# A change to a kernel

A Trainium2 kernel in Tile for eight cores. Each change is traced through the code before it is run; then its result is given, and at the end why.

## The inputs

From the reference program:

~~~python
D_MODEL = 1024
BATCH = 1
SEQ = 1024
DEPTH = 1
N_META = 16
HEAD_DIM = 64
CONV_WIDTH = D_MODEL // 4
CONV_HEADS = CONV_WIDTH // HEAD_DIM
CONV_K = 3
POOL_WIDTH = D_MODEL // 4
POOL_WINDOWS = (2, 4, 8, 16)
N_POOL_GROUPS = len(POOL_WINDOWS)
PG = POOL_WIDTH // N_POOL_GROUPS
ATTN_WIDTH = D_MODEL // 2
ATTN_HEADS = ATTN_WIDTH // HEAD_DIM
MIX_WIDTH = CONV_WIDTH + POOL_WIDTH + ATTN_WIDTH
IN_WIDTH = 3 * CONV_WIDTH + POOL_WIDTH + 3 * ATTN_WIDTH
D_FF = 4 * D_MODEL
Q_BLOCK = 128
EPS = 1e-6
SPLITS = (CONV_WIDTH, 2 * CONV_WIDTH, 3 * CONV_WIDTH,
          3 * CONV_WIDTH + POOL_WIDTH,
          3 * CONV_WIDTH + POOL_WIDTH + ATTN_WIDTH,
          3 * CONV_WIDTH + POOL_WIDTH + 2 * ATTN_WIDTH)
kernel_name = "hybrid_conv_pool_stickbreak_trunk"
_drawn_inputs = setup_float32
def setup_float32(seed: int = 0) -> dict:
    key = jax.random.key(0)
    ks = jax.random.split(key, 12)
    f32 = jnp.float32
    nrm = lambda k, s: jax.random.normal(k, s, f32)
    return {
        "x": nrm(ks[0], (BATCH, SEQ, D_MODEL)),
        "meta_tokens": nrm(ks[1], (N_META, D_MODEL)),
        "g_mix": 1.0 + 0.02 * nrm(ks[2], (DEPTH, D_MODEL)),
        "w_in": nrm(ks[3], (DEPTH, D_MODEL, IN_WIDTH)) * D_MODEL ** -0.5,
        "w_conv": nrm(ks[4], (DEPTH, CONV_K, CONV_WIDTH)) * CONV_K ** -0.5,
        "w_pool": nrm(ks[5], (DEPTH, N_POOL_GROUPS, PG, PG)) * PG ** -0.5,
        "pool_scale": 1.0 + 0.02 * nrm(ks[6], (DEPTH, POOL_WIDTH)),
        "w_out": nrm(ks[7], (DEPTH, MIX_WIDTH, D_MODEL)) * MIX_WIDTH ** -0.5,
        "g_mlp": 1.0 + 0.02 * nrm(ks[8], (DEPTH, D_MODEL)),
        "w_up": nrm(ks[9], (DEPTH, D_MODEL, D_FF)) * D_MODEL ** -0.5,
        "w_down": nrm(ks[10], (DEPTH, D_FF, D_MODEL)) * D_FF ** -0.5,
        "g_final": 1.0 + 0.02 * nrm(ks[11], (D_MODEL,)),
    }
def setup_float32(seed=0):
    import zlib
    import numpy as np
    out = dict(_drawn_inputs(seed))
    spreads = {}
    factors = {'meta_tokens': 2.744,
     'g_mix': 2.988,
     'pool_scale': 31.506,
     'g_mlp': 13.403,
     'g_final': 7.973}
    for name, (base, spread) in spreads.items():
        noise = np.random.default_rng([zlib.crc32(name.encode()), seed]).standard_normal(out[name].shape)
        drawn = base * np.exp(spread * noise) if base else spread * noise
        out[name] = __import__('jax').numpy.asarray(drawn.astype(out[name].dtype))
    for name, factor in factors.items():
        out[name] = (out[name] * factor).astype(out[name].dtype)
    return out
def setup_inputs():
    return {k: jnp.asarray(v).astype(jnp.bfloat16) for k, v in setup_float32(0).items()}
~~~

## The kernel

This version passes the check below.

~~~python
from contextlib import ExitStack
import numpy as np
import concourse.bass as bass
from concourse import mybir
from concourse.libnrt import PhysicalAddress, logical_to_physical_core_id
from concourse.masks import make_identity
from concourse.replica_groups import get_dma_mask_from_physical
F32 = mybir.dt.float32
BF = mybir.dt.bfloat16
AF = mybir.ActivationFunctionType
ALU = mybir.AluOpType
ET = mybir.EngineType
EPS = 1e-6
GROUP = [list(range(8))]
def input_shard_spec():
    return {
        "w_up": (None, None, "hbm"),
        "w_down": (None, None, "hbm"),
        "w_out": (None, None, "hbm"),
    }
def target(arm, rank):
    logical = arm.logical - arm.logical % 8 + rank
    phys = logical_to_physical_core_id(logical, arm.node_id_4)
    mask = get_dma_mask_from_physical(arm.pa.phys, phys)
    return PhysicalAddress.from_phys(phys, node_id=arm.node_id_4), mask
def pieces_of(m):
    n = -(-(16 + 128 * m) // 512)
    base, extra = divmod(m, n)
    sizes = [base + (1 if j >= n - extra else 0) for j in range(n)]
    cuts, at = [], 0
    for s in sizes:
        cuts.append((at, at + s))
        at += s
    return cuts
def kernel(tc, ins, outs):
    nc = tc.nc
    x, meta, w_in = ins["x"], ins["meta_tokens"], ins["w_in"]
    w_up, w_down, w_out = ins["w_up"], ins["w_down"], ins["w_out"]
    out = outs[0]
    V, S, G, T, Y = nc.vector, nc.scalar, nc.gpsimd, nc.tensor, nc.sync
    pid = Y.partition_id()
    par = Y.snap(pid % 2)
    opar = Y.snap(1 - par)
    pair = Y.snap(pid // 2)
    pid_t = T.partition_id()
    win = T.snap((pid_t // 2) * 1024)
    coef = np.zeros((2, 128, 5), np.float32)
    for p in range(2):
        for half in range(2):
            w = (2, 4, 8, 16)[2 * p + half]
            for c, j in enumerate((0, 1, 2, 4, 8)):
                coef[p, 64 * half : 64 * half + 64, c] = (1.0 / w if j < w else 0.0) - (j == 0)
    coef_d = nc.inline_tensor(coef.reshape(256, 5))
    es = ExitStack()
    sb = es.enter_context(tc.sbuf_pool(name="sb", bufs=1))
    ring2 = es.enter_context(tc.sbuf_pool(name="ring2", bufs=2))
    ring3 = es.enter_context(tc.sbuf_pool(name="ring3", bufs=3))
    xpool = es.enter_context(tc.sbuf_pool(name="xp", bufs=5))
    xT = sb.tile([128, 9, 8, 128], BF, name="xT")
    yr = [sb.tile([128, 8, 64], BF, name=f"yr{t}") for t in range(2)]
    ycp_o = sb.tile([128, 2, 2, 128], BF, name="ycp_o")
    hT_o = [sb.tile([128, 4, 128], BF, name=f"hT_o{t}") for t in range(2)]
    hs_o = sb.tile([128, 2], F32, name="hs_o")
    mT_o = [[sb.tile([128, 8, 128], BF, name=f"mT_o{t}{i}") for i in range(2)] for t in range(2)]
    og = [sb.tile([128, 8, 257], mybir.dt.int32, name=f"og{t}") for t in range(2)]
    with es, tc.collective(
        replica_groups=GROUP,
        shared_outs=[
            xT[:, 5:9], yr[0][:], yr[1][:], ycp_o[:], hT_o[0][:], hT_o[1][:], hs_o[:],
            *[m[:] for mt in mT_o for m in mt], og[0][:], og[1][:],
        ],
        sems=13,
    ) as cc, tc.manual_schedule():
        S_X, S_A2A, S_YCP, S_H, S_HS, S_M, S_G = 0, 1, 3, 4, 6, 7, 11
        def pair_send(dst, src, sem):
            for arm in tc.SwitchCoreId([ET.Pool]):
                pa, mask = target(arm, (arm.logical % 8) ^ 1)
                cc.remote_dma(
                    dst, src, remote_sem=cc.sems[sem], pid=pa.pnc, routing_id=pa.rid, dma_engine_mask=mask
                )
                cc.wait_inc(cc.sems[sem], bin(mask).count("1"), acquire=[dst])
        recent = []
        def load(dst, src, paced=True):
            i = Y.dma_start(out=dst, in_=src)
            if paced and len(recent) >= 3:
                tc.add_manual_dep(
                    i.ins, recent[-3].ins.name,
                    mybir.DependencyInfo(mybir.DependencyClass.Sync, mybir.DependencyReason.DATA),
                    reason="pace",
                )
            recent.append(i)
            return i
        ident = sb.tile([128, 128], BF, name="ident")
        make_identity(nc, ident[:])
        xm = sb.tile([16, 1024], BF, name="xm")
        xo = sb.tile([128, 2, 512], BF, name="xo")
        xq = x[0].rearrange("(t q p) d -> q p t d", t=2, p=128)
        own = xpool.tile([128, 1024], BF, name="xt")
        load(own[:], xq[bass.ds(pair, 1), :, 1, :].rearrange("o p d -> (o p) d"), False)
        load(
            xo[:, 1, :], xq[bass.ds(pair, 1), :, 1, bass.ds(par * 512, 512)].rearrange("o p d -> (o p) d"), False
        )
        load(xm[:], meta[:, :], False)
        xts = []
        def load_x(i):
            t_ = xpool.tile([128, 1024], BF, name="xt")
            load(t_[:], x[0, 128 * i : 128 * i + 128, :], False)
            xts.append(t_)
        load_x(0)
        prow = sb.tile([16, 128], BF, name="prow")
        load(prow[0:8, :], ins["g_mix"][0].rearrange("(a b) -> a b", b=128), False)
        load(
            prow[8:12, :], ins["g_mlp"][0].rearrange("(a b) -> a b", b=128)[bass.ds(par * 4, 4), :], False
        )
        load(prow[12:13, :], ins["pool_scale"][:, bass.ds(par * 128, 128)], False)
        load(prow[13:16, :], ins["w_conv"][0, :, bass.ds(par * 128, 128)], False)
        load_x(1)
        w_ina = w_in[0].rearrange("(a p) n -> p a n", p=128)
        wqkv = sb.tile([128, 8, 192], BF, name="wqkv")
        for c in (1, 0, 2):
            load(wqkv[:, :, 64 * c : 64 * c + 64], w_ina[:, :, bass.ds(pid * 64 + (1024 + 512 * c), 64)], False)
        load_x(2)
        load_x(3)
        wcp = [ring2.tile([128, 4, 512], BF, name="wcp") for _ in range(2)]
        for c in (2, 1, 0, 3):
            for h in range(2):
                load(
                    wcp[h][:, :, 128 * c : 128 * c + 128],
                    w_ina[:, 4 * h : 4 * h + 4, bass.ds(par * 128 + 256 * c, 128)],
                )
        cf = sb.tile([128, 5], F32, name="cf")
        load(cf[:], coef_d[:][bass.ds(par * 128, 128), :])
        wblk = sb.tile([128, 128], BF, name="wblk")
        V.memset(wblk[:], 0.0)
        for g in range(2):
            load(
                wblk[64 * g : 64 * g + 64, 64 * g : 64 * g + 64],
                ins["w_pool"][0].rearrange("g c d -> (g c) d")[bass.ds(par * 128 + 64 * g, 64), :],
            )
        load(xo[:, 0, :], xq[bass.ds(pair, 1), :, 0, bass.ds(par * 512, 512)].rearrange("o p d -> (o p) d"))
        wo = sb.tile([128, 8, 512], BF, name="wo")
        wor = w_out[0]
        for k, row in enumerate((par * 128, par * 128 + 256, opar * 128, opar * 128 + 256)):
            load(wo[:, k, :], wor[bass.ds(row, 128), :])
        for h in range(2):
            load(
                wo[:, 4 + 2 * h : 6 + 2 * h, :],
                wor[512 + 256 * h : 768 + 256 * h, :].rearrange("(a p) n -> p a n", p=128),
            )
        gf = sb.tile([128, 512], BF, name="gf")
        load(gf[:], ins["g_final"][bass.ds(par * 512, 512)].partition_broadcast(128))
        wu = [sb.tile([128, 8, 512], BF, name=f"wu{i}") for i in range(4)]
        w_upa = w_up[0].rearrange("(a p) n -> p a n", p=128)
        for i in range(4):
            for half, p_ in ((0, par), (1, opar)):
                for q in range(2):
                    load(
                        wu[i][:, 4 * half + 2 * q : 4 * half + 2 * q + 2, :],
                        w_upa[:, bass.ds(p_ * 4 + 2 * q, 2), 512 * i : 512 * i + 512],
                    )
        w_dna = w_down[0].rearrange("(a p) n -> p a n", p=128)
        wd = []
        def load_wd(i, tile_):
            p_ = par if i < 4 else opar
            for q in range(2):
                load(
                    tile_[:, 1024 * q : 1024 * q + 1024].rearrange("p (a n) -> p a n", a=2),
                    w_dna[:, bass.ds(p_ * 16 + (4 * (i % 4) + 2 * q), 2), :],
                )
            wd.append(tile_)
        for i in range(4):
            load_wd(i, sb.tile([128, 2048], BF, name=f"wd{i}"))
        mask = sb.tile([128, 128], BF, name="mask")
        G.memset(mask[:], 0.0)
        G.affine_select(
            out=mask[:], in_=mask[:], pattern=[[-1, 128]], compare_op=ALU.is_gt, fill=-30000.0, base=0,
            channel_multiplier=1,
        )
        mhalf = sb.tile([128, 8], F32, name="mhalf")
        G.memset(mhalf[:], -0.5)
        VV = sb.tile([128, 9, 64], BF, name="VV")
        G.memset(VV[:, 0, :], 0.0)
        NB = 3
        aa = [sb.tile([128, 9 * 128], BF, name=f"aa{i}") for i in range(NB)]
        for a_ in aa:
            G.memset(a_[:, 16:128], 0.0)
        mm = es.enter_context(tc.psum_pool(name="mm", bufs=3))
        pt = es.enter_context(tc.psum_pool(name="pt", bufs=2))
        pz = es.enter_context(tc.psum_pool(name="pz", bufs=2))
        pv = es.enter_context(tc.psum_pool(name="pv", bufs=1))
        ss = sb.tile([128, 6], F32, name="ss")
        rs = sb.tile([128, 6], F32, name="rs")
        def stat(i, src, n):
            junk = ring2.tile([128, 1024], BF, name="xn")
            S.activation(junk[0:n, :], src[0:n, :], AF.Square, accum_out=ss[0:n, i : i + 1])
            V.tensor_scalar(rs[0:n, i : i + 1], ss[0:n, i : i + 1], 1.0 / 1024, EPS, ALU.mult, ALU.add)
            G.tensor_tensor(rs[0:n, i : i + 1], rs[0:n, i : i + 1], mhalf[0:n, 0:1], ALU.pow)
        xgs = sb.tile([128, 4, 128], BF, name="xgs")
        stat(5, own, 128)
        stat(0, xm, 16)
        stat(1, xts[0], 128)
        xn = ring2.tile([128, 1024], BF, name="xn")
        V.tensor_scalar(xn[:, 0:512], xo[:, 1, :], rs[:, 5:6], None, ALU.mult)
        tp = pt.tile([128, 8, 128], BF, name="tp")
        for k in range(4):
            T.transpose(tp[:, k, :], xn[:, 128 * k : 128 * k + 128], ident[:])
        V.tensor_copy(xgs[:], tp[:, 0:4, :])
        inc = cc.remote_dma_broadcast_einops(
            xT[:, 5:9].rearrange("p j (h k) t -> p (j h) (k t)", h=2), xgs[:].rearrange("p k t -> p (k t)"),
            remote_sem=cc.sems[S_X], repeat="R p f -> S p R f",
        )
        cc.wait_inc(cc.sems[S_X], inc, acquire=[xT[:, 5:9]])
        def norm_tile(i):
            n = 16 if i == 0 else 128
            src = xm if i == 0 else xts[i - 1]
            xn = ring2.tile([128, 1024], BF, name="xn")
            V.tensor_scalar(xn[0:n, :], src[0:n, :], rs[0:n, i : i + 1], None, ALU.mult)
            tp = pt.tile([128, 8, 128], BF, name="tp")
            for k in range(8):
                T.transpose(tp[:, k, 0:n], xn[0:n, 128 * k : 128 * k + 128], ident[0:n, 0:n])
            V.tensor_copy(xT[:, i, :, 128 - n : 128], tp[:, :, 0:n])
        norm_tile(0)
        norm_tile(1)
        pc_p = pt.tile([128, 16], BF, name="tp")
        T.transpose(pc_p[:], prow[:], ident[0:16, 0:16])
        pc = sb.tile([128, 16], F32, name="pc")
        V.tensor_copy(pc[:], pc_p[:])
        stat(2, xts[1], 128)
        norm_tile(2)
        for k in range(8):
            V.tensor_scalar(wqkv[:, k, :], wqkv[:, k, :], pc[:, k : k + 1], None, ALU.mult)
        QT = sb.tile([64, 1024], BF, name="QT")
        KT = sb.tile([64, 1040], BF, name="KT")
        def project(t0, nt):
            if t0 == 0:
                kp = mm.tile([128, 512], F32, name="mm")
                for k in range(8):
                    T.matmul(
                        kp[0:64, 0:16], lhsT=wqkv[:, k, 64:128], rhs=xT[:, 0, k, 112:128],
                        start=(k == 0), stop=(k == 7),
                    )
                S.copy(KT[:, 0:16], kp[0:64, 0:16])
            n = 128 * nt
            qk = mm.tile([128, 512], F32, name="mm")
            for k in range(8):
                T.matmul(
                    qk[:, 0:n].rearrange("p (t n) -> p t n", t=nt), lhsT=wqkv[:, k, 0:128],
                    rhs=xT[:, 1 + t0 : 1 + t0 + nt, k, :], start=(k == 0), stop=(k == 7),
                )
            S.copy(QT[:, 128 * t0 : 128 * t0 + n], qk[0:64, 0:n])
            V.tensor_copy(KT[:, 16 + 128 * t0 : 16 + 128 * t0 + n], qk[64:128, 0:n])
            vp = mm.tile([128, 512], F32, name="mm")
            if t0 == 0:
                for k in range(8):
                    T.matmul(
                        vp[0:16, 256:320], lhsT=xT[:, 0, k, 112:128], rhs=wqkv[:, k, 128:192],
                        start=(k == 0), stop=(k == 7),
                    )
            for t in range(nt):
                for k in range(8):
                    T.matmul(
                        vp[:, 64 * t : 64 * t + 64], lhsT=xT[:, 1 + t0 + t, k, :], rhs=wqkv[:, k, 128:192],
                        start=(k == 0), stop=(k == 7),
                    )
            if t0 == 0:
                S.copy(VV[0:16, 0, :], vp[0:16, 256:320])
            S.copy(VV[:, 1 + t0 : 1 + t0 + nt, :].rearrange("p a b -> p (a b)"), vp[:, 0 : 64 * nt])
        ysrc = [sb.tile([128, 8, 64], BF, name=f"ysrc{t}") for t in range(2)]
        blocks = {}
        pieces = []
        for i in range(8):
            for b0, b1 in reversed(pieces_of(i + 1)):
                pieces.append((i, b0, b1))
        def stage_a(s):
            i, b0, b1 = pieces[s]
            diag = b1 == i + 1
            k0 = 0 if b0 == 0 else 16 + 128 * b0
            k1 = 16 + 128 * b1
            n = k1 - k0
            if diag:
                P_ = ring2.tile([128, 1041], F32, name="P")
                blocks[i] = P_
                V.memset(P_[:, k1 : k1 + 1], 1.0)
            P_ = blocks[i]
            a_ = aa[i % NB]
            z = pz.tile([128, 512], F32, name="z")
            if diag:
                T.matmul(
                    z[:, n - 128 : n], lhsT=ident[:], rhs=mask[:], start=True, stop=False, skip_group_check=True
                )
            T.matmul(
                z[:, 0:n], lhsT=QT[:, 128 * i : 128 * i + 128], rhs=KT[:, k0:k1], start=not diag, stop=True,
                skip_group_check=True,
            )
            p_ = ring2.tile([128, 512], F32, name="p")
            S.activation(p_[:, 0:n], z[:, 0:n], AF.Sigmoid, scale=-0.125)
            V.tensor_tensor_scan(
                P_[:, k0:k1][:, ::-1], p_[:, 0:n][:, ::-1], p_[:, 0:n][:, ::-1],
                1.0 if diag else P_[:, k1 : k1 + 1], ALU.mult, ALU.bypass,
            )
            if b0 == 0:
                G.tensor_tensor(a_[:, 0:16], P_[:, 1:17], P_[:, 0:16], ALU.subtract)
            kk = 16 + 128 * b0
            G.tensor_tensor(
                a_[:, 128 + 128 * b0 : 128 + 128 * b1], P_[:, kk + 1 : k1 + 1], P_[:, kk:k1], ALU.subtract
            )
        aTs = {}
        yvs = {}
        def stage_b(s):
            i, b0, b1 = pieces[s]
            lo = 0 if b0 == 0 else b0 + 1
            nb = b1 + 1 - lo
            tp = pt.tile([128, 8, 128], BF, name="tp")
            for b in range(nb):
                T.transpose(tp[:, b, :], aa[i % NB][:, 128 * (lo + b) : 128 * (lo + b) + 128], ident[:])
            aT = ring3.tile([128, 5, 128], BF, name="aT")
            S.copy(aT[:, 0:nb, :], tp[:, 0:nb, :])
            aTs[s] = aT
        def stage_c(s):
            i, b0, b1 = pieces[s]
            lo = 0 if b0 == 0 else b0 + 1
            nb = b1 + 1 - lo
            diag = b1 == i + 1
            if diag:
                yvs[i] = pv.tile([128, 64], F32, name="av")
            for b in reversed(range(nb)):
                T.matmul(
                    yvs[i][:], lhsT=aTs[s][:, b, :], rhs=VV[:, lo + b, :], start=(diag and b == nb - 1),
                    stop=(lo + b == 0),
                )
            if lo == 0:
                s0 = 2 * (i % 4)
                V.tensor_copy(
                    ysrc[i // 4][:, s0 : s0 + 2, :], yvs[i][:].unsqueeze(1).broadcast_to([128, 2, 64])
                )
        def send_y(t):
            inc = cc.remote_dma_broadcast_einops(
                yr[t][:], ysrc[t][:], remote_sem=cc.sems[S_A2A + t], rearrange="R p S f -> S p R f"
            )
            cc.wait_inc(cc.sems[S_A2A + t], inc, acquire=[yr[t][:]])
        dg = sb.tile([128, 3, 128], BF, name="dg")
        pw = sb.tile([128, 5, 128], BF, name="pw")
        ycp = sb.tile([128, 2, 2, 128], BF, name="ycp")
        cx = sb.tile([128, 2, 144], F32, name="cx")
        cs = sb.tile([128, 2, 144], BF, name="cs")
        cb = sb.tile([128, 2, 128], F32, name="cb")
        pin = sb.tile([128, 2, 144], BF, name="pin")
        xf = xT[:].rearrange("p j k t -> p (j k t)")
        def conv_weights():
            for j in range(3):
                G.tensor_scalar(dg[:, j, :], ident[:], pc[:, 13 + j : 14 + j], 1.0, ALU.mult, ALU.mult)
            for j in range(5):
                G.tensor_scalar(pw[:, j, :], wblk[:], cf[:, j : j + 1], 1.0, ALU.mult, ALU.mult)
        def scale_wcp(c):
            for k in range(8):
                w_ = wcp[k // 4][:, k % 4, 128 * c : 128 * c + 128]
                V.tensor_scalar(w_, w_, pc[:, k : k + 1], None, ALU.mult)
        def cproj(c):
            ps_ = mm.tile([128, 512], F32, name="mm")
            for k in range(8):
                w_ = wcp[k // 4][:, k % 4, 128 * c : 128 * c + 128]
                for t in range(2):
                    T.matmul(
                        ps_[:, 144 * t + 16 : 144 * t + 144], lhsT=w_,
                        rhs=xf[:, bass.ds(win + (1024 * (1 + 4 * t) + 128 * k), 128)],
                        start=(k == 0 and t == 0), stop=(k == 7), skip_group_check=True,
                    )
                    T.matmul(
                        ps_[:, 144 * t : 144 * t + 16], lhsT=w_,
                        rhs=xf[:, bass.ds(win + (1024 * 4 * t + 128 * k + 112), 16)],
                        start=False, stop=(k == 7), skip_group_check=True,
                    )
            return ps_[:, 0:288].rearrange("p (t n) -> p t n", t=2)
        def conv_a():
            S.copy(cx[:], cproj(2))
        def conv_b():
            V.tensor_mul(cs[:], cproj(1), cx[:])
        def conv_c():
            S.copy(cb[:], cproj(0)[:, :, 16:144])
        def conv_d():
            S.copy(pin[:], cproj(3))
        def conv_e():
            cvp = mm.tile([128, 512], F32, name="mm")
            cv = cvp[:, 0:256].rearrange("p (t n) -> p t n", t=2)
            for j in range(3):
                T.matmul(cv, lhsT=dg[:, j, :], rhs=cs[:, :, 14 + j : 14 + j + 128], start=(j == 0), stop=(j == 2))
            V.tensor_mul(ycp[:, 0, :, :], cv, cb[:])
            plp = mm.tile([128, 512], F32, name="mm")
            pl = plp[:, 0:256].rearrange("p (t n) -> p t n", t=2)
            for j in range(16):
                cat = 0 if j == 0 else 1 if j == 1 else 2 if j < 4 else 3 if j < 8 else 4
                T.matmul(pl, lhsT=pw[:, cat, :], rhs=pin[:, :, 16 - j : 144 - j], start=(j == 0), stop=(j == 15))
            V.tensor_scalar(ycp[:, 1, :, :], pl, pc[:, 12:13], None, ALU.mult)
        h32 = sb.tile([128, 2, 512], F32, name="h32")
        hs = sb.tile([128, 2], F32, name="hs")
        hTm = [sb.tile([128, 4, 128], BF, name=f"hTm{t}") for t in range(2)]
        def hx(t):
            hp = mm.tile([128, 512], F32, name="mm")
            for k in range(4):
                src = ycp if k < 2 else ycp_o
                T.matmul(
                    hp[:], lhsT=src[:, k % 2, t, :], rhs=wo[:, k, :], start=(k == 0), stop=(k == 3)
                )
            V.tensor_add(h32[:, t, :], hp[:], xo[:, t, :])
        yTs = {}
        def y_transpose(t):
            tp = pt.tile([128, 8, 128], BF, name="tp")
            for c in range(4):
                T.transpose(tp[:, c, :], yr[t][:, 2 * c : 2 * c + 2, :].rearrange("p a b -> p (a b)"), ident[:])
            yT = ring2.tile([128, 512], BF, name="hb")
            V.tensor_copy(yT[:], tp[:, 0:4, :].rearrange("p a b -> p (a b)"))
            yTs[t] = yT
        hbs = {}
        def h_attn(t):
            hp = mm.tile([128, 512], F32, name="mm")
            for c in range(4):
                T.matmul(
                    hp[:], lhsT=yTs[t][:, 128 * c : 128 * c + 128], rhs=wo[:, 4 + c, :],
                    start=(c == 0), stop=(c == 3),
                )
            hb = ring2.tile([128, 512], BF, name="hb")
            V.tensor_add(hb[:], hp[:], h32[:, t, :])
            V.tensor_add(h32[:, t, :], hp[:], h32[:, t, :])
            hbs[t] = hb
        def h_transpose(t):
            tp = pt.tile([128, 8, 128], BF, name="tp")
            for k in range(4):
                T.transpose(tp[:, k, :], hbs[t][:, 128 * k : 128 * k + 128], ident[:])
            for k in range(4):
                V.tensor_scalar(hTm[t][:, k, :], tp[:, k, :], pc[:, 8 + k : 9 + k], None, ALU.mult)
            pair_send(hT_o[t][:], hTm[t][:], S_H + t)
            junk = ring2.tile([128, 512], BF, name="hb")
            S.activation(junk[:], h32[:, t, :], AF.Square, accum_out=hs[:, t : t + 1])
        mT = [[sb.tile([128, 8, 128], BF, name=f"mT{t}{i}") for i in range(2)] for t in range(2)]
        def mlp_up(t, g):
            ups = [mm.tile([128, 512], F32, name="mm") for _ in range(2)]
            for half in range(2):
                for j in range(2):
                    for kk in range(4 * half, 4 * half + 4):
                        src = hTm[t] if half == 0 else hT_o[t]
                        for f in range(4):
                            T.matmul(
                                ups[j][:, 128 * f : 128 * f + 128],
                                lhsT=wu[2 * g + j][:, kk, 128 * f : 128 * f + 128], rhs=src[:, kk % 4, :],
                                start=(kk == 0 and f == 0), stop=(kk == 7), skip_group_check=True,
                            )
            for j in range(2):
                rl = ring2.tile([128, 512], F32, name="p")
                S.activation(rl[:], ups[j][:], AF.Relu)
                V.tensor_mul(
                    mT[t][g][:, 4 * j : 4 * j + 4, :].rearrange("p a b -> p (a b)"), rl[:], rl[:]
                )
            pair_send(mT_o[t][g][:], mT[t][g][:], S_M + 2 * t + g)
        r2 = sb.tile([128, 2], F32, name="r2")
        def mlp_down(t):
            dp = mm.tile([128, 512], F32, name="mm")
            for k in range(32):
                src = mT[t][k // 8] if k < 16 else mT_o[t][(k - 16) // 8]
                T.matmul(
                    dp[:], lhsT=src[:, k % 8, :], rhs=wd[k // 4][:, 512 * (k % 4) : 512 * (k % 4) + 512],
                    start=(k == 0), stop=(k == 31),
                )
            h2 = ring2.tile([128, 512], F32, name="p")
            V.scalar_tensor_tensor(h2[:], dp[:], r2[:, t : t + 1], h32[:, t, :], ALU.mult, ALU.add)
            og_s = ring2.tile([128, 257], mybir.dt.int32, name="og_s")
            junk = ring2.tile([128, 512], BF, name="hb")
            S.activation(junk[:], h2[:], AF.Square, accum_out=og_s[:, 256:257].bitcast(F32))
            V.tensor_mul(og_s[:, 0:256].bitcast(BF), h2[:], gf[:])
            inc = cc.remote_dma_broadcast_einops(
                og[t][:], og_s[:], remote_sem=cc.sems[S_G + t], repeat="R p f -> S p R f"
            )
            cc.wait_inc(cc.sems[S_G + t], inc, acquire=[og[t][:]])
        def finish(t):
            st = sb.tile([128, 4], F32, name=f"st{t}")
            stv = og[t][:, :, 256:257].rearrange("p (a b) f -> p a b f", b=2).bitcast(F32)
            V.tensor_add(st[:].unsqueeze(2), stv[:, :, 0, :], stv[:, :, 1, :])
            V.tensor_scalar(st[:], st[:], 1.0 / 1024, EPS, ALU.mult, ALU.add)
            G.tensor_tensor(st[:], st[:], mhalf[:, 0:4], ALU.pow)
            for q in range(4):
                fin = xpool.tile([128, 1024], BF, name="xt")
                for hf in range(2):
                    src = og[t][:, 2 * q + hf, 0:256].bitcast(BF)
                    if hf == 0:
                        V.tensor_scalar(fin[:, 512 * hf : 512 * hf + 512], src, st[:, q : q + 1], None, ALU.mult)
                    else:
                        S.activation(fin[:, 512 * hf : 512 * hf + 512], src, AF.Copy, scale=st[:, q : q + 1])
                Y.dma_start(out=out[0, 512 * t + 128 * q : 512 * t + 128 * q + 128, :], in_=fin[:])
        project(0, 2)
        stat(3, xts[2], 128)
        norm_tile(3)
        stat(4, xts[3], 128)
        norm_tile(4)
        stage_a(0)
        stage_a(1)
        project(2, 2)
        conv_weights()
        stage_a(2)
        stage_b(0)
        stage_a(3)
        stage_b(1)
        stage_c(0)
        project(4, 4)
        stage_a(4)
        stage_b(2)
        stage_c(1)
        stage_a(5)
        stage_b(3)
        stage_c(2)
        scale_wcp(2)
        stage_a(6)
        conv_a()
        stage_b(4)
        stage_c(3)
        stage_a(7)
        scale_wcp(1)
        conv_b()
        stage_b(5)
        stage_c(4)
        stage_a(8)
        send_y(0)
        scale_wcp(0)
        conv_c()
        stage_b(6)
        stage_c(5)
        stage_a(9)
        scale_wcp(3)
        conv_d()
        stage_b(7)
        stage_c(6)
        stage_a(10)
        conv_e()
        stage_b(8)
        stage_c(7)
        stage_a(11)
        pair_send(ycp_o[:], ycp[:], S_YCP)
        y_transpose(0)
        stage_b(9)
        stage_c(8)
        stage_a(12)
        stage_b(10)
        stage_c(9)
        stage_a(13)
        hx(0)
        h_attn(0)
        stage_b(11)
        stage_c(10)
        for i in (4, 5):
            load_wd(i, ring2.tile([128, 1041], F32, name="P")[:].bitcast(BF))
        hx(1)
        stage_b(12)
        stage_c(11)
        h_transpose(0)
        stage_b(13)
        stage_c(12)
        stage_c(13)
        send_y(1)
        for i in (6, 7):
            load_wd(i, ring2.tile([128, 4, 512], BF, name="wcp")[:].rearrange("p a n -> p (a n)"))
        mlp_up(0, 0)
        y_transpose(1)
        h_attn(1)
        h_transpose(1)
        mlp_up(0, 1)
        pair_send(hs_o[:], hs[:], S_HS)
        mlp_up(1, 0)
        mlp_up(1, 1)
        V.tensor_add(r2[:], hs[:], hs_o[:])
        V.tensor_scalar(r2[:], r2[:], 1.0 / 1024, EPS, ALU.mult, ALU.add)
        V.reciprocal(r2[:], r2[:])
        mlp_down(0)
        finish(0)
        mlp_down(1)
        finish(1)
~~~

## The check

Each version is built for the chip and then run in the instruction-level simulator with its race detector on. The run must end, and the outputs must be finite and agree with the reference within bounds. A version can fail by a data race, a semaphore race, a deadlock, NaN or inf, wrong values, a read of memory that it has not written, or a refusal by the build. The simulator fills memory that was never written with NaN and refuses most reads of bytes that still belong to an earlier tile. Tile gives a tile its slot at its first write; tiles of one tag take their slots in the order in which the code first writes them, while other ready work may be reordered; a deadlock over slots is found when the kernel is built.

## Change 1, to the kernel above

~~~diff
--- before.py
+++ after.py
@@ -17,6 +17,11 @@
         "w_up": (None, None, "hbm"),
         "w_down": (None, None, "hbm"),
         "w_out": (None, None, "hbm"),
+        "g_mlp": (None, "hbm"),
+        "pool_scale": (None, "hbm"),
+        "w_conv": (None, None, "hbm"),
+        "w_pool": (None, "hbm", None, None),
+        "g_final": ("hbm",),
     }
 def target(arm, rank):
     logical = arm.logical - arm.logical % 8 + rank
@@ -90,9 +95,30 @@
                 )
             recent.append(i)
             return i
+        warm = sb.tile([1, 1], F32, name="warm")
+        V.memset(warm[:], 0.0)
+        xts = []
+        def load_x(i):
+            t_ = xpool.tile([128, 1024], BF, name="xt")
+            load(t_[:], x[0, 128 * i : 128 * i + 128, :], False)
+            xts.append(t_)
+        load_x(0)
+        S.activation(warm[:], warm[:], AF.Sigmoid)
+        prow = sb.tile([20, 128], BF, name="prow")
+        wblk = sb.tile([128, 128], BF, name="wblk")
+        V.memset(wblk[:], 0.0)
+        gf = sb.tile([128, 512], BF, name="gf")
+        xm = sb.tile([16, 1024], BF, name="xm")
+        for dst, src in (
+            (prow[0:8, :], ins["g_mix"][0].rearrange("(a b) -> a b", b=128)),
+            (prow[8:12, :], ins["g_mlp"][0].rearrange("(a b) -> a b", b=128)),
+            (prow[12:13, :], ins["pool_scale"][:, :]),
+            (prow[13:16, :], ins["w_conv"][0]),
+            (xm[:], meta[:, :]),
+        ):
+            S.dma_start(out=dst, in_=src)
         ident = sb.tile([128, 128], BF, name="ident")
         make_identity(nc, ident[:])
-        xm = sb.tile([16, 1024], BF, name="xm")
         xo = sb.tile([128, 2, 512], BF, name="xo")
         xq = x[0].rearrange("(t q p) d -> q p t d", t=2, p=128)
         own = xpool.tile([128, 1024], BF, name="xt")
@@ -100,20 +126,7 @@
         load(
             xo[:, 1, :], xq[bass.ds(pair, 1), :, 1, bass.ds(par * 512, 512)].rearrange("o p d -> (o p) d"), False
         )
-        load(xm[:], meta[:, :], False)
-        xts = []
-        def load_x(i):
-            t_ = xpool.tile([128, 1024], BF, name="xt")
-            load(t_[:], x[0, 128 * i : 128 * i + 128, :], False)
-            xts.append(t_)
-        load_x(0)
-        prow = sb.tile([16, 128], BF, name="prow")
-        load(prow[0:8, :], ins["g_mix"][0].rearrange("(a b) -> a b", b=128), False)
-        load(
-            prow[8:12, :], ins["g_mlp"][0].rearrange("(a b) -> a b", b=128)[bass.ds(par * 4, 4), :], False
-        )
-        load(prow[12:13, :], ins["pool_scale"][:, bass.ds(par * 128, 128)], False)
-        load(prow[13:16, :], ins["w_conv"][0, :, bass.ds(par * 128, 128)], False)
+        load(prow[16:20, :], ins["g_mix"][0].rearrange("(a b) -> a b", b=128)[bass.ds(par * 4, 4), :], False)
         load_x(1)
         w_ina = w_in[0].rearrange("(a p) n -> p a n", p=128)
         wqkv = sb.tile([128, 8, 192], BF, name="wqkv")
@@ -130,12 +143,9 @@
                 )
         cf = sb.tile([128, 5], F32, name="cf")
         load(cf[:], coef_d[:][bass.ds(par * 128, 128), :])
-        wblk = sb.tile([128, 128], BF, name="wblk")
-        V.memset(wblk[:], 0.0)
         for g in range(2):
             load(
-                wblk[64 * g : 64 * g + 64, 64 * g : 64 * g + 64],
-                ins["w_pool"][0].rearrange("g c d -> (g c) d")[bass.ds(par * 128 + 64 * g, 64), :],
+                wblk[64 * g : 64 * g + 64, 64 * g : 64 * g + 64], ins["w_pool"][0, g],
             )
         load(xo[:, 0, :], xq[bass.ds(pair, 1), :, 0, bass.ds(par * 512, 512)].rearrange("o p d -> (o p) d"))
         wo = sb.tile([128, 8, 512], BF, name="wo")
@@ -147,8 +157,7 @@
                 wo[:, 4 + 2 * h : 6 + 2 * h, :],
                 wor[512 + 256 * h : 768 + 256 * h, :].rearrange("(a p) n -> p a n", p=128),
             )
-        gf = sb.tile([128, 512], BF, name="gf")
-        load(gf[:], ins["g_final"][bass.ds(par * 512, 512)].partition_broadcast(128))
+        load(gf[:], ins["g_final"][0:512].partition_broadcast(128))
         wu = [sb.tile([128, 8, 512], BF, name=f"wu{i}") for i in range(4)]
         w_upa = w_up[0].rearrange("(a p) n -> p a n", p=128)
         for i in range(4):
@@ -190,45 +199,45 @@
         pv = es.enter_context(tc.psum_pool(name="pv", bufs=1))
         ss = sb.tile([128, 6], F32, name="ss")
         rs = sb.tile([128, 6], F32, name="rs")
-        def stat(i, src, n):
+        srcs = [xm, *xts, own]
+        def stat(i):
+            n = 16 if i == 0 else 128
             junk = ring2.tile([128, 1024], BF, name="xn")
-            S.activation(junk[0:n, :], src[0:n, :], AF.Square, accum_out=ss[0:n, i : i + 1])
-            V.tensor_scalar(rs[0:n, i : i + 1], ss[0:n, i : i + 1], 1.0 / 1024, EPS, ALU.mult, ALU.add)
+            S.activation(junk[0:n, :], srcs[i][0:n, :], AF.Square, accum_out=ss[0:n, i : i + 1])
+        def rstd(i):
+            n = 16 if i == 0 else 128
+            G.tensor_scalar(rs[0:n, i : i + 1], ss[0:n, i : i + 1], 1.0 / 1024, EPS, ALU.mult, ALU.add)
             G.tensor_tensor(rs[0:n, i : i + 1], rs[0:n, i : i + 1], mhalf[0:n, 0:1], ALU.pow)
         xgs = sb.tile([128, 4, 128], BF, name="xgs")
-        stat(5, own, 128)
-        stat(0, xm, 16)
-        stat(1, xts[0], 128)
-        xn = ring2.tile([128, 1024], BF, name="xn")
-        V.tensor_scalar(xn[:, 0:512], xo[:, 1, :], rs[:, 5:6], None, ALU.mult)
-        tp = pt.tile([128, 8, 128], BF, name="tp")
-        for k in range(4):
-            T.transpose(tp[:, k, :], xn[:, 128 * k : 128 * k + 128], ident[:])
-        V.tensor_copy(xgs[:], tp[:, 0:4, :])
-        inc = cc.remote_dma_broadcast_einops(
-            xT[:, 5:9].rearrange("p j (h k) t -> p (j h) (k t)", h=2), xgs[:].rearrange("p k t -> p (k t)"),
-            remote_sem=cc.sems[S_X], repeat="R p f -> S p R f",
-        )
-        cc.wait_inc(cc.sems[S_X], inc, acquire=[xT[:, 5:9]])
+        pc = sb.tile([128, 20], F32, name="pc")
+        def params():
+            pc_p = pt.tile([128, 20], BF, name="tp")
+            T.transpose(pc_p[:], prow[:], ident[0:20, 0:20])
+            V.tensor_copy(pc[:], pc_p[:])
+        def own_tile():
+            rstd(5)
+            xn = ring2.tile([128, 1024], BF, name="xn")
+            V.tensor_scalar(xn[:, 0:512], xo[:, 1, :], rs[:, 5:6], None, ALU.mult)
+            tp = pt.tile([128, 8, 128], BF, name="tp")
+            for k in range(4):
+                T.transpose(tp[:, k, :], xn[:, 128 * k : 128 * k + 128], ident[:])
+            for k in range(4):
+                V.tensor_scalar(xgs[:, k, :], tp[:, k, :], pc[:, 16 + k : 17 + k], None, ALU.mult)
+            inc = cc.remote_dma_broadcast_einops(
+                xT[:, 5:9].rearrange("p j (h k) t -> p (j h) (k t)", h=2), xgs[:].rearrange("p k t -> p (k t)"),
+                remote_sem=cc.sems[S_X], repeat="R p f -> S p R f",
+            )
+            cc.wait_inc(cc.sems[S_X], inc, acquire=[xT[:, 5:9]])
         def norm_tile(i):
             n = 16 if i == 0 else 128
-            src = xm if i == 0 else xts[i - 1]
+            rstd(i)
             xn = ring2.tile([128, 1024], BF, name="xn")
-            V.tensor_scalar(xn[0:n, :], src[0:n, :], rs[0:n, i : i + 1], None, ALU.mult)
+            V.tensor_scalar(xn[0:n, :], srcs[i][0:n, :], rs[0:n, i : i + 1], None, ALU.mult)
             tp = pt.tile([128, 8, 128], BF, name="tp")
             for k in range(8):
                 T.transpose(tp[:, k, 0:n], xn[0:n, 128 * k : 128 * k + 128], ident[0:n, 0:n])
-            V.tensor_copy(xT[:, i, :, 128 - n : 128], tp[:, :, 0:n])
-        norm_tile(0)
-        norm_tile(1)
-        pc_p = pt.tile([128, 16], BF, name="tp")
-        T.transpose(pc_p[:], prow[:], ident[0:16, 0:16])
-        pc = sb.tile([128, 16], F32, name="pc")
-        V.tensor_copy(pc[:], pc_p[:])
-        stat(2, xts[1], 128)
-        norm_tile(2)
-        for k in range(8):
-            V.tensor_scalar(wqkv[:, k, :], wqkv[:, k, :], pc[:, k : k + 1], None, ALU.mult)
+            for k in range(8):
+                V.tensor_scalar(xT[:, i, k, 128 - n : 128], tp[:, k, 0:n], pc[:, k : k + 1], None, ALU.mult)
         QT = sb.tile([64, 1024], BF, name="QT")
         KT = sb.tile([64, 1040], BF, name="KT")
         def project(t0, nt):
@@ -351,10 +360,6 @@
                 G.tensor_scalar(dg[:, j, :], ident[:], pc[:, 13 + j : 14 + j], 1.0, ALU.mult, ALU.mult)
             for j in range(5):
                 G.tensor_scalar(pw[:, j, :], wblk[:], cf[:, j : j + 1], 1.0, ALU.mult, ALU.mult)
-        def scale_wcp(c):
-            for k in range(8):
-                w_ = wcp[k // 4][:, k % 4, 128 * c : 128 * c + 128]
-                V.tensor_scalar(w_, w_, pc[:, k : k + 1], None, ALU.mult)
         def cproj(c):
             ps_ = mm.tile([128, 512], F32, name="mm")
             for k in range(8):
@@ -379,17 +384,24 @@
             S.copy(cb[:], cproj(0)[:, :, 16:144])
         def conv_d():
             S.copy(pin[:], cproj(3))
+        psum2 = [sb.tile([128, 2, 144], BF, name=f"psum{w}") for w in (2, 4, 8)]
+        def window_sums():
+            for i, w in enumerate((1, 2, 4)):
+                src = pin if i == 0 else psum2[i - 1]
+                G.tensor_tensor(
+                    psum2[i][:, :, 2 * w - 1 : 144], src[:, :, 2 * w - 1 : 144], src[:, :, w - 1 : 144 - w], ALU.add
+                )
         def conv_e():
             cvp = mm.tile([128, 512], F32, name="mm")
             cv = cvp[:, 0:256].rearrange("p (t n) -> p t n", t=2)
             for j in range(3):
                 T.matmul(cv, lhsT=dg[:, j, :], rhs=cs[:, :, 14 + j : 14 + j + 128], start=(j == 0), stop=(j == 2))
             V.tensor_mul(ycp[:, 0, :, :], cv, cb[:])
+        def conv_f():
             plp = mm.tile([128, 512], F32, name="mm")
             pl = plp[:, 0:256].rearrange("p (t n) -> p t n", t=2)
-            for j in range(16):
-                cat = 0 if j == 0 else 1 if j == 1 else 2 if j < 4 else 3 if j < 8 else 4
-                T.matmul(pl, lhsT=pw[:, cat, :], rhs=pin[:, :, 16 - j : 144 - j], start=(j == 0), stop=(j == 15))
+            for c, (src, lag) in enumerate(((pin, 0), (pin, 1), (psum2[0], 2), (psum2[1], 4), (psum2[2], 8))):
+                T.matmul(pl, lhsT=pw[:, c, :], rhs=src[:, :, 16 - lag : 144 - lag], start=(c == 0), stop=(c == 4))
             V.tensor_scalar(ycp[:, 1, :, :], pl, pc[:, 12:13], None, ALU.mult)
         h32 = sb.tile([128, 2, 512], F32, name="h32")
         hs = sb.tile([128, 2], F32, name="hs")
@@ -485,77 +497,49 @@
                     else:
                         S.activation(fin[:, 512 * hf : 512 * hf + 512], src, AF.Copy, scale=st[:, q : q + 1])
                 Y.dma_start(out=out[0, 512 * t + 128 * q : 512 * t + 128 * q + 128, :], in_=fin[:])
+        for i in (1, 5, 0, 2, 3, 4):
+            stat(i)
+        params()
+        norm_tile(1)
+        own_tile()
+        norm_tile(0)
+        norm_tile(2)
         project(0, 2)
-        stat(3, xts[2], 128)
+        conv_weights()
         norm_tile(3)
-        stat(4, xts[3], 128)
         norm_tile(4)
         stage_a(0)
         stage_a(1)
         project(2, 2)
-        conv_weights()
         stage_a(2)
         stage_b(0)
         stage_a(3)
         stage_b(1)
         stage_c(0)
+        stage_a(4)
         project(4, 4)
-        stage_a(4)
-        stage_b(2)
-        stage_c(1)
-        stage_a(5)
-        stage_b(3)
-        stage_c(2)
-        scale_wcp(2)
-        stage_a(6)
-        conv_a()
-        stage_b(4)
-        stage_c(3)
-        stage_a(7)
-        scale_wcp(1)
-        conv_b()
-        stage_b(5)
-        stage_c(4)
-        stage_a(8)
-        send_y(0)
-        scale_wcp(0)
-        conv_c()
-        stage_b(6)
-        stage_c(5)
-        stage_a(9)
-        scale_wcp(3)
-        conv_d()
-        stage_b(7)
-        stage_c(6)
-        stage_a(10)
-        conv_e()
-        stage_b(8)
-        stage_c(7)
-        stage_a(11)
-        pair_send(ycp_o[:], ycp[:], S_YCP)
-        y_transpose(0)
-        stage_b(9)
-        stage_c(8)
-        stage_a(12)
-        stage_b(10)
-        stage_c(9)
-        stage_a(13)
-        hx(0)
-        h_attn(0)
-        stage_b(11)
-        stage_c(10)
-        for i in (4, 5):
-            load_wd(i, ring2.tile([128, 1041], F32, name="P")[:].bitcast(BF))
-        hx(1)
-        stage_b(12)
-        stage_c(11)
-        h_transpose(0)
-        stage_b(13)
-        stage_c(12)
+        fill = {
+            2: conv_a, 3: conv_b, 4: conv_d, 5: conv_c, 6: conv_e, 7: conv_f,
+            8: lambda: y_transpose(0), 9: lambda: hx(0), 10: lambda: h_attn(0), 11: lambda: hx(1),
+            12: lambda: h_transpose(0),
+        }
+        late = {4: window_sums, 6: lambda: send_y(0), 8: lambda: pair_send(ycp_o[:], ycp[:], S_YCP)}
+        for s in range(2, 14):
+            if s + 3 < 14:
+                stage_a(s + 3)
+            if s in late:
+                late[s]()
+            if s in fill:
+                fill[s]()
+            if s == 11:
+                for i in (4, 5):
+                    load_wd(i, ring2.tile([128, 1041], F32, name="P")[:].bitcast(BF))
+                for i in (6, 7):
+                    load_wd(i, ring2.tile([128, 4, 512], BF, name="wcp")[:].rearrange("p a n -> p (a n)"))
+            stage_b(s)
+            stage_c(s - 1)
         stage_c(13)
         send_y(1)
-        for i in (6, 7):
-            load_wd(i, ring2.tile([128, 4, 512], BF, name="wcp")[:].rearrange("p a n -> p (a n)"))
         mlp_up(0, 0)
         y_transpose(1)
         h_attn(1)
~~~

### Trace

1. The diff, hunk by hunk.
   - `input_shard_spec`: five new "hbm" entries (g_mlp, pool_scale, w_conv, w_pool, g_final).
   - Head: `warm` tile with a Sigmoid; `xts`/`load_x` move up; `prow` becomes [20, 128]; `wblk`, `gf`, `xm` are created earlier; five loads issue from `S.dma_start`.
   - `prow[16:20]` is loaded from g_mix with `par * 4`; the old prow loads go.
   - `wblk` and `gf` sources lose their `par` offsets.
   - `stat` splits into `stat`/`rstd`; `params`, `own_tile` are added; gains move from the weights into xT and xgs.
   - `scale_wcp` is removed.
   - `psum2` tiles, `window_sums` and `conv_f` are added; the pool loop goes from 16 to 5 matmuls.
   - The tail becomes a loop over `fill` and `late`, with stage_a three pieces ahead.

2. Sharding. Does each shortened source hold the half that the removed offset chose? The passing code reads only columns 0:2048 of w_up and 512 of w_out per core, so "hbm" splits an axis in two, and w_out's 512 columns are added to `xo`, which is cut by `par * 512`. The local half is therefore half `par`. g_mlp gives 512 = 4 rows of 128, pool_scale 128, w_conv [3, 128], w_pool two groups (2·par + g), g_final 512. Each equals the old slice.

3. `prow` and `pc`. Rows 0–7 are g_mix, 8–11 g_mlp, 12 pool_scale, 13–15 w_conv, 16–19 own half of g_mix: 20 rows, all written before `params()` transposes them with `ident[0:20, 0:20]`. The transpose output has 20 two-byte elements, an even count starting at the tile's base, which the Trainium skill's PSUM page states places each at its own address. Columns 12, 13+j and 8+k keep their meaning.

4. Gains. `norm_tile(i)` multiplies tile k by `pc[:, k]`; `own_tile` multiplies its four tiles by `pc[:, 16 + k]`, the half `par` of d, matching `xo[:, 1, :]`. xT blocks 0–4 and 5–8 thus hold x·rstd·g_mix, and wqkv and wcp are unscaled. The product is the same. `params()` runs before `norm_tile(1)` and `own_tile()`, so `pc` is written first.

5. `srcs = [xm, *xts, own]`: all four load_x calls precede it, so indices are 0, 1–4, 5. Tag "xt" holds x0, own, x1, x2, x3: five tiles for five slots. `stat` in order 1, 5, 0, 2, 3, 4 takes six "xn" junk tiles through two slots, each free after its one Square. `rstd` runs on GpSimd in SBUF only: legal.

6. Is `aa[i % 3]` overwritten by the deeper lead? Pieces: s = 0, 1, 2 are i = 0, 1, 2; 3–4 are i = 3; 5–6 i = 4; 7–8 i = 5; 9–10 i = 6; 11–13 i = 7. stage_a(3) (i = 3, slot 0) follows stage_b(0). At s = 2 stage_a(5) (i = 4, slot 1) follows stage_b(1). At s = 4 stage_a(7) (slot 2) follows stage_b(2). At s = 6 stage_a(9) (slot 0) follows stage_b(4). At s = 8 stage_a(11) (slot 1) follows stage_b(6). No overwrite.

7. Slots. The last P tile is first written in stage_a(11), at s = 8; stage_a(13) is issued at s = 10. The loads of wd 4 and 5 into tag "P" come at s = 11, so every user of the old P tiles is already in program order. "wcp" for wd 6 and 7 follows conv_c at s = 5, its last reader. aT has at most two live in three slots. No cycle is seen.

8. Window arithmetic. w = 1: psum2[0][1:144] = pin[1:144] + pin[0:143]. w = 2: psum2[1][3:144] = psum2[0][3:144] + psum2[0][1:142]. w = 4: psum2[2][7:144] = psum2[1][7:144] + psum2[1][3:140]. `conv_f` reads lag 2 at 14:142, lag 4 at 12:140, lag 8 at 8:136, all inside the written ranges, covering j = 2–3, 4–7, 8–15. Algebra and bounds are right.

9. Who writes `pin` before `window_sums` reads it? The only writer is `conv_d`: `S.copy(pin[:], cproj(3))`. `fill` has `4: conv_d`; `late` has `4: window_sums`. The loop body runs `late[s]()` and only then `fill[s]()`. Trip s = 2: stage_a(5), no late, conv_a. Trip s = 3: stage_a(6), conv_b. Trip s = 4: stage_a(7), then window_sums, then conv_d. So the GpSimd instruction reading pin[:, :, 1:144] and pin[:, :, 0:143] is traced before any write of pin.

10. Could Tile reorder the write ahead? Dependencies come from the traced accesses in code order: the later S.copy is a write after that read and must follow it. The lambda question does not arise: both entries are plain functions called at once. `pin` is made once from `sb` with no memset, so at the read it has not even a slot. The first read touches memory never written.

11. Other `late` entries: send_y(0) at s = 6 follows stage_c(4), called at s = 5, which finishes i = 3 and so ysrc[0]. pair_send of ycp at s = 8 follows conv_e (6) and conv_f (7). y_transpose(0) at 8 follows send_y(0); hx(0) at 9 follows the pair_send. These close.

12. Forecast. Sharding, gains, slots and the aa ring hold. The s = 4 trip puts window_sums before conv_d on every schedule; had it run on filler, NaN would follow, but the unwritten read is met first.

Verdict before the run: it reads memory that it has not written, or goes out of bounds (chance of passing: 3 in 100).

### Result

The version read memory that it had not written, or went out of bounds.

~~~text
concourse.bass_interp.WorkerFailure: Worker process crashed during simulation: 1 (exit code 1), 2 (exit code 1), 3 (exit code 1), 4 (exit code 1), 5 (exit code 1), 6 (exit code 1), 7 (exit code 1), 8 (exit code 1)
Worker 1 raised RuntimeError: Attempt to read data for sbuf tensor pin_260 (id: 64) accessed memory that's uninitialized
(The other workers' errors are in this exception's `raised`, and on stderr.)
~~~

## Trying a fix

Steps 9 and 10 found this fault. The message's sbuf tensor `pin_260`, reported by worker 1, is `pin`, which `window_sums` reads in trip 4 before `conv_d`. The sums need a place between `conv_d` and `conv_f`; `late` entry 5 supplies it with one changed key.

~~~diff
--- before.py
+++ after.py
@@ -524,5 +524,5 @@
             12: lambda: h_transpose(0),
         }
-        late = {4: window_sums, 6: lambda: send_y(0), 8: lambda: pair_send(ycp_o[:], ycp[:], S_YCP)}
+        late = {5: window_sums, 6: lambda: send_y(0), 8: lambda: pair_send(ycp_o[:], ycp[:], S_YCP)}
         for s in range(2, 14):
             if s + 3 < 14:
~~~

In trip 5 `pin` is already written by trip 4, and `conv_f` reads the three `psum2` tiles only in trip 7. The move adds no tile and no slot. The remaining risk is what the first fault hid: the bf16 rounding of the window sums and the local halves of the newly sharded inputs. Bounds and order agree on all of these, so a pass is likely. Chance of passing: 86 in 100.

The patched version passed the check.

The pass confirms that `window_sums` finds `pin` written and that the other hunks hold together under the check, though none was tested alone; the patched version was not run on a chip. The patch cures the fault, since the real producer now comes first. It gives up one trip of lead: the sums are now issued behind `stage_a(8)`. Calling `window_sums` at the end of `conv_d` would also mend it.

## Why change 1 failed

Tile takes dependencies from the accesses in the order in which the code issues them, so a write traced later is ordered behind the read and cannot supply it. This rests on the check's rules and on the loop, which looks in `late` before `fill`. Before the change, `conv_d()` was called ahead of `conv_e()`, which then held the pool matmuls, so the order of the calls protected `pin`.

A chip would be harmed (not run): the three `psum2` sums would be built from whatever bytes lie in that slot, giving wrong pool outputs for the windows of 4, 8 and 16. The window of 2 has zero coefficients on those sums, so it would be spared unless the stale bytes give NaN or inf.

The trace in hindsight. The trace's forecast was right. Step 9 decided it, by following the order of the two tables within one trip, and step 10 closed the way out by reordering. Step 4 on the gains holds, and so does step 7 on the "P" slots: recounted, the last `stage_a` call comes at s = 10, one trip ahead of the loads at s = 11. The patched version differs by one key, and its pass settles the doubts on sharding, gains and window arithmetic together, as far as the check goes.

To carry over. When calls are moved into per-trip tables, run the trip where a producer and its consumer share a key and check which table is called first; Tile orders accesses as the code issues them and does not supply a later write to an earlier read.
